# Decoder stack with SSD, short convolution, MLA, retention, memory attention and MLP

A Trainium2 kernel in Tile, and a series of changes to it. Each change is traced through the code, then its result is given.

`PLAN` lists weight blocks, and `run_stream` walks their subs: each row group of a weight block is loaded into a `raw` tile, split into `hi` and `lo` float32r parts by ScalarE and VectorE, and multiplied on TensorE into a two-bank tile of `psg`. When a job's last sub is emitted, its `post` generator is spawned as a task, and `step_tasks` advances the tasks between subs, so evacuation, norms, convolutions and attention are interleaved with the stream. Activations live in `Feat` objects, pairs of high and low parts in tiles of tag `u`, and `drive` holds a sub back until its k-tiles are in `done`. Python state (`L0`, `L1`, `RT`, `kv`, `free_banks`) fixes the order in which tasks emit instructions, while Tile derives semaphores and slots from the accesses to each tile. Tags `u` and `h` have 29 and 13 slots, and four PSUM banks of tag `b` serve the tasks.

## The inputs

The reference program's inputs, by name, type and shape:

~~~text
x: float32 [1, 256, 2048]
mem: float32 [1, 256, 2048]
positions: int32 [1, 256]
mem_norm_w: float32 [2048]
norm0_w: float32 [2048]
w_in0: float32 [2048, 10272]
sc_conv_w: float32 [3, 1024]
ssd_conv_w: float32 [4, 3072]
ssd_conv_b: float32 [3072]
ssd_dt_bias: float32 [32]
ssd_a_log: float32 [32]
ssd_d: float32 [32]
ssd_norm_w: float32 [2048]
mem_k0: float32 [2048, 512]
mem_v0: float32 [2048, 512]
w_out0: float32 [3584, 2048]
norm1_w: float32 [2048]
w_in1: float32 [2048, 4416]
mla_q_norm_w: float32 [768]
mla_kv_norm_w: float32 [512]
mla_w_uq: float32 [768, 3072]
mla_w_ukv: float32 [512, 4096]
mem_k1: float32 [2048, 512]
mem_v1: float32 [2048, 512]
w_out1: float32 [2560, 2048]
final_norm_w: float32 [2048]
norm1_2: float32 [1, 2048]
norm2_2: float32 [1, 2048]
final_norm_2: float32 [2048]
ret_w_in_2: float32 [1, 2048, 12288]
ret_gn_gain_2: float32 [1, 8, 512]
ret_w_out_2: float32 [1, 4096, 2048]
gdn_w_in_2: float32 [0, 2048, 8224]
gdn_conv_w_2: float32 [0, 4, 6144]
gdn_a_log_2: float32 [0, 16]
gdn_dt_bias_2: float32 [0, 16]
gdn_norm_gain_2: float32 [0, 128]
gdn_w_out_2: float32 [0, 2048, 2048]
gla_w_in_2: float32 [0, 2048, 6160]
gla_w_gate_up_2: float32 [0, 16, 1024]
gla_gate_bias_2: float32 [0, 1024]
gla_norm_gain_2: float32 [0, 4, 512]
gla_w_out_2: float32 [0, 2048, 2048]
lru_w_in_2: float32 [0, 2048, 4096]
lru_conv_w_2: float32 [0, 4, 2048]
lru_conv_b_2: float32 [0, 2048]
lru_w_rgate_2: float32 [0, 16, 128, 128]
lru_b_rgate_2: float32 [0, 16, 128]
lru_w_igate_2: float32 [0, 16, 128, 128]
lru_b_igate_2: float32 [0, 16, 128]
lru_lambda_2: float32 [0, 2048]
lru_w_out_2: float32 [0, 2048, 2048]
mlp_w_up_2: float32 [1, 2048, 8192]
mlp_w_down_2: float32 [1, 8192, 2048]
~~~

## The kernel

This version passes the check below. Parts that the changes do not touch are left out, as marked.

~~~python
import numpy as np
import concourse.bass as bass
import concourse.tile as tile
from concourse import mybir
from concourse._compat import with_exitstack
F32 = mybir.dt.float32
F32R = mybir.dt.float32r
I32 = mybir.dt.int32
AF = mybir.ActivationFunctionType
ALU = mybir.AluOpType
AX = mybir.AxisListType
PSUM = bass.MemoryType.PSUM
D = 2048
T = 256
EPS = 1e-6
N_UNIT = 29
N_HALF = 13
N_SPLIT = 4
AHEAD = 2
MLP_PARTS = (6, 5, 5)
def rows(n, k0=0):
    return [(k0 + k, min(4, n - k)) for k in range(0, n, 4)]
def make_plan():
    plan = []
    def put(key, w, groups, c0, n=512, cols=None):
        plan.append((key, w, groups, np.arange(c0, c0 + n) if cols is None else cols))
    def put_a(key, w, c0, which=(0, 1)):
        for i in which:
            put(key + (i,), w, [(0, 8), (8, 8)], c0 + i * 256, 256)
    k16 = rows(16)
    put(("mv", 0), "mem_v0", [(0, 1), (1, 1), (2, 2)] + rows(12, 4), 0)
    put_a(("mk", 0), "mem_k0", 0)
    put(("mv", 1), "mem_v1", k16, 0)
    put_a(("mk", 1), "mem_k1", 0)
    for i in range(3):
        put(("dtm", i), "w_in0", k16, 9216 + i * 352, 352)
    put_a(("B",), "w_in0", 8192)
    put_a(("C",), "w_in0", 8704)
    for g in range(4):
        put_a(("xs", g), "w_in0", 6144 + g * 512)
        put_a(("sz", g), "w_in0", 4096 + g * 512)
    for j in range(2):
        for what, c0 in (("c", 1024), ("v", 2048), ("z", 3072), ("b", 0)):
            put_a(("sc", what, j), "w_in0", c0 + j * 512)
    for cb in range(4):
        put(("out0", cb), "w_out0", rows(4, 24) + rows(16, 8) + rows(8), cb * 512)
    for j in range(2):
        put(("cq", j), "w_in1", k16, j * 384, 384)
    for j in range(2):
        put(("ck", j), "w_in1", k16, 768 + j * 288, 288)
    put_a(("mq",), "w_in1", 3392)
    put_a(("mz",), "w_in1", 3904)
    r = np.arange(128)
    for pr in range(8):
        b = pr * 384
        put(("uq", pr), "mla_w_uq", rows(6), 0,
            cols=np.concatenate([b + r, b + 192 + r, b + 128 + r[:64], b + 320 + r[:64]]))
        b = pr * 512
        put(("ukv", pr), "mla_w_ukv", rows(4), 0,
            cols=np.concatenate([b + r, b + 256 + r, b + 128 + r, b + 384 + r]))
        put_a(("zc", pr // 2), "w_in1", 1344 + pr // 2 * 512, (pr % 2,))
    for cb in range(4):
        put(("out1", cb), "w_out1", [(16, 4)] + rows(16), cb * 512)
    def ret_pair(pr):
        put_a(("q", pr), "ret_w_in_2", pr * 512)
        put_a(("k", pr), "ret_w_in_2", 2048 + pr * 512)
        for h in (2 * pr, 2 * pr + 1):
            put(("v", h), "ret_w_in_2", k16, 4096 + h * 512)
            put(("g", h), "ret_w_in_2", k16, 8192 + h * 512)
    def ret_out(pr):
        for cb in range(4):
            put(("rout", pr, cb), "ret_w_out_2", rows(8, pr * 8), cb * 512)
# ... lines 73 to 78 left out
    for i, n in enumerate(MLP_PARTS):
        for j in range(j0, j0 + n):
            put_a(("up", j), "mlp_w_up_2", j * 512)
        for cb in range(4):
            put(("down", i, cb), "mlp_w_down_2", rows(4 * n, 4 * j0), cb * 512)
        j0 += n
    return plan
PLAN = make_plan()
VECS = [("mem_norm_w", 16), ("norm0_w", 16), ("norm1_w", 16), ("final_norm_w", 16), ("norm1_2", 16),
        ("norm2_2", 16), ("ssd_norm_w", 16), ("mla_q_norm_w", 6), ("mla_kv_norm_w", 4),
        ("sc_conv_w", 24), ("ssd_conv_w", 96), ("ssd_conv_b", 24), ("ret_gn_gain_2", 32)]
NVEC = sum(n for _, n in VECS)
# ... lines 91 to 93 left out
    def __init__(self, ap):
        self.ap = ap
@with_exitstack
def block_kernel(ctx, tc, a, out):
    nc = tc.nc
    wraw = ctx.enter_context(tc.tile_pool(name="wraw", bufs=3))
    wsp = ctx.enter_context(tc.tile_pool(name="wsp", bufs=N_SPLIT))
    cst = ctx.enter_context(tc.tile_pool(name="cst", bufs=1))
    unit = ctx.enter_context(tc.tile_pool(name="unit", bufs=N_UNIT))
    half = ctx.enter_context(tc.tile_pool(name="half", bufs=N_HALF))
    tiny = ctx.enter_context(tc.tile_pool(name="tiny", bufs=24))
    psg = ctx.enter_context(tc.tile_pool(name="psg", bufs=2, space=PSUM))
    psb = ctx.enter_context(tc.tile_pool(name="psb", bufs=4, space=PSUM))
    serial = [0]
    free_banks = [4]
    def nm(s):
        serial[0] += 1
        return f"{s}_{serial[0]}"
    def U(shape, dt=F32, name="u"):
        return unit.tile(shape, dt, tag="u", name=nm(name))
    def H(shape, dt=F32, name="h"):
        return half.tile(shape, dt, tag="h", name=nm(name))
    def S(shape, name="s"):
        return tiny.tile(shape, F32, tag="t", name=nm(name))
    def C(shape, name, dt=F32):
        return cst.tile(shape, dt, name=name)
    def bank(shape, name):
        while free_banks[0] == 0:
            yield
        free_banks[0] -= 1
        return psb.tile(shape, F32, tag="b", name=nm(name))
    def rel():
        free_banks[0] += 1
    def wait(n):
        for _ in range(n):
            yield
    def tt(o, x, y, op):
        nc.vector.tensor_tensor(o, x, y, op)
# ... lines 132 to 136 left out
    def stt(o, x, s, y, o1, o2):
        nc.vector.scalar_tensor_tensor(o, x, s, y, o1, o2)
    def act(o, x, f, **kw):
        nc.scalar.activation(o, x, f, **kw)
    def mm(o, l, r, start, stop=True):
        nc.tensor.matmul(o, l, r, start=start, stop=stop, skip_group_check=True)
    def flat(ap):
        n = "abcd"[:ap.ndim - 1]
        return ap.rearrange(f"p {' '.join(n)} -> p ({' '.join(n)})")
    def split_to(hi, lo, x):
        nc.scalar.copy(hi, x)
        tt(lo, x, hi.bitcast(F32), ALU.subtract)
# ... lines 149 to 167 left out
    def col(name, i):
        return pv[:, voff[name] + i:voff[name] + i + 1]
# ... lines 170 to 178 left out
    class Feat:
# ... lines 180 to 183 left out
        def alloc(self, u, nk=4):
            for k in range(0, nk, 2):
                self.t[u * 2 + k // 2] = U([128, 2, 2, 256], F32R, self.name)
        def hi(self, kt, n=1):
            t = self.t[kt // 2]
            return t[:, kt % 2, 0, :] if n == 1 else t[:, :, 0, :]
        def lo(self, kt, n=1):
            t = self.t[kt // 2]
            return t[:, kt % 2, 1, :] if n == 1 else t[:, :, 1, :]
        def both(self, kt):
            return self.t[kt // 2][:, kt % 2, :, :].rearrange("p a c -> p (a c)")
        def mark(self, u, k0=0, n=4):
            self.done.update(u * 4 + k for k in range(k0, k0 + n))
        def write(self, kt, src, n=1):
            split_to(self.hi(kt, n), self.lo(kt, n), src)
        def write_scaled(self, kt, n, src, w):
            for k in range(n):
                act(self.hi(kt + k), src(k), AF.Copy, scale=w(k))
            for k in range(n):
                stt(self.lo(kt + k), src(k), w(k), self.hi(kt + k).bitcast(F32), ALU.mult, ALU.subtract)
    def lay_a(nf):
        def f(ps):
            return [("A", ps[:, i, :], (i * 128, (i + 1) * 128), i, 0) for i in range(nf)]
        return f
    def lay_uq(ps):
        v = flat(ps)
        return [("A3", v[:, i * 256:(i + 1) * 256], (i * 128, (i + 1) * 128), i // 2, 0) for i in range(3)]
    def lay_b(ncols):
        def f(ps):
            return [("B", ps[:, t, 0:ncols], (0, ncols), t, t) for t in range(2)]
        return f
    def lay_ukv(ps):
        return ([("A3", ps[:, 0, h * 256:(h + 1) * 256], (h * 128, h * 128 + 128), 0, 0) for h in range(2)]
                + [("B", ps[:, 1, t * 256:(t + 1) * 256], (256, 512), 1, t) for t in range(2)])
    halves = {}
    def merged(post):
        def make(key, i):
            def f(ps):
                low = H([128, 2, 256], F32, "low")
                nc.scalar.copy(low, ps[:, :, 256:512])
                yield
                if key not in halves:
                    halves[key] = [U([128, 4, 256], F32, "blk"), 0]
                u = halves[key][0]
                tt(u[:, 2 * i:2 * i + 2, :], ps[:, :, 0:256], low, ALU.add)
                halves[key][1] += 1
                if halves[key][1] == 2:
                    halves.pop(key)
                    yield
                    yield from post(u)
            return f
        return make
    def add_job(entry, x, layout, post):
# ... lines 237 to 241 left out
        for gi, (k0, nk) in enumerate(groups):
# ... lines 243 to 247 left out
            for s0 in range(0, nk, step):
                s = Job()
                s.job, s.gi, s.k0, s.nk, s.s0, s.src = job, gi, k0, nk, s0, src
                s.n = min(step, nk - s0)
                s.first = gi == 0 and s0 == 0
                s.last = gi == len(groups) - 1 and s0 + s.n >= nk
                subs.append(s)
        by_key[key] = job
    def emit_dma(m):
        s = subs[m]
        if m in pre_dma:
            pre_dma[m]()
        if s.s0 == 0:
            raw = wraw.tile([128, 2048], F32, tag="raw", name=nm("raw"))
            v = raw[:, 0:s.nk * s.job.ncols]
            (nc.scalar if m == 3 else nc.sync).dma_start(v, s.src)
            raws[(s.job.key, s.gi)] = v.rearrange("p (k c) -> p k c", c=s.job.ncols)
    def emit_split(m):
        s = subs[m]
        n, nc_ = s.n, s.job.ncols
        src = raws[(s.job.key, s.gi)][:, s.s0:s.s0 + n, :]
        hi = wsp.tile([128, 1024], F32R, tag="hi", name=nm("hi"))
        lo = wsp.tile([128, 1024], F32R, tag="lo", name=nm("lo"))
        hv_ = hi[:, 0:n * nc_].rearrange("p (k c) -> p k c", c=nc_)
        lv_ = lo[:, 0:n * nc_].rearrange("p (k c) -> p k c", c=nc_)
        split_to(hv_, lv_, src)
        splits[m] = (hv_, lv_)
    def emit_mm(m, only=None):
        s = subs[m]
        job = s.job
        if s.first and job.ps is None:
            job.ps = psg.tile([128, 2, 512], F32, tag="g", name=nm("g"))
        hv_, lv_ = splits[m]
        for k in range(s.n):
            kt = s.k0 + s.s0 + k
            xh, xl, xb = job.x.hi(kt), job.x.lo(kt), job.x.both(kt)
            for kind, dst, (c0, c1), bk, t in job.layout(job.ps):
                if only is not None and t != only:
                    continue
                wh, wl = hv_[:, k, c0:c1], lv_[:, k, c0:c1]
                if kind == "A":
                    trio = ((dst, wh, xb), (dst[:, 0:256], wl, xh))
                elif kind == "A3":
                    trio = ((dst, wh, xh), (dst, wh, xl), (dst, wl, xh))
                else:
                    sh, sl = xh[:, t * 128:t * 128 + 128], xl[:, t * 128:t * 128 + 128]
                    trio = ((dst, sh, wh), (dst, sh, wl), (dst, sl, wh))
                for d, l, r in trio:
                    mm(d, l, r, start=bk not in job.started, stop=False)
                    job.started.add(bk)
    def spawn(gen):
        tasks.append(gen)
    def step_tasks():
        for g in list(tasks):
# ... lines 302 to 305 left out
    def run_stream():
        n = len(subs)
        at = {"dma": 0, "split": 0}
        def dma_to(limit):
            while at["dma"] < n and at["dma"] <= limit:
                emit_dma(at["dma"])
                at["dma"] += 1
        def drive(cond):
            guard = 0
            while not cond():
                step_tasks()
                guard += 1
                assert guard < 3000, "stuck"
        for m, s in enumerate(subs):
            if s.first and s.job.key in hooks:
                hooks[s.job.key]()
            while at["split"] < n and at["split"] <= m + (min(AHEAD, m) if m < n - 4 else 3):
                dma_to(at["split"])
                emit_split(at["split"])
                at["split"] += 1
            dma_to(min(at["split"] + 3, m + 3))
            drive(lambda: all(k in s.job.x.done for k in range(s.k0 + s.s0, s.k0 + s.s0 + s.n)))
            if m < n - 2:
                emit_mm(m)
                del splits[m]
                if s.last:
                    spawn(s.job.post(s.job.ps))
                step_tasks()
        for t in range(2):
            for m in (n - 2, n - 1):
                emit_mm(m, only=t)
            final_rows(subs[-1].job.ps, t)
        drive(lambda: not tasks)
    def evac_tr(feat, u, kp, ps, wcol):
        feat.write_scaled(u * 4 + kp, 2, lambda k: ps[:, k, :], lambda k: wcol(kp + k))
        feat.mark(u, kp, 2)
    def tr_block(src, feat, u, wcol, nk=4):
        feat.alloc(u, nk)
        held = []
        for kp in range(0, nk, 2):
            ps = yield from bank([128, 2, 256], "tr")
            for i in range(2):
                for t in range(2):
                    nc.tensor.transpose(ps[:, i, t * 128:(t + 1) * 128], src(t, kp + i), ident)
            held.append((kp, ps))
        yield
        for kp, ps in held:
            evac_tr(feat, u, kp, ps, wcol)
            rel()
    def tr_plain(dst, src):
        held = []
        for hp in range(2):
            ps = yield from bank([128, 2, 256], "trp")
            for i in range(2):
                for t in range(2):
                    h = hp * 2 + i
                    nc.tensor.transpose(ps[:, i, t * 128:(t + 1) * 128], src[:, t, h * 128:(h + 1) * 128], ident)
            held.append(ps)
        yield
        for hp in range(2):
            nc.scalar.copy(dst[:, hp * 2:hp * 2 + 2, :], held[hp])
            rel()
    def ssq(dst, src):
        junk = H(list(src.shape), F32, "junk")
        act(junk, src, AF.Square, accum_out=dst)
    def rstd_from(dst, sums, n, ncols):
        v = S([128, ncols])
        ts(v, sums, 1.0 / n, EPS, ALU.mult, ALU.add)
        nc.gpsimd.tensor_tensor(dst, v, mhalf[:, 0:ncols], ALU.pow)
    def token_stats(idx, cb, u):
        for t in range(2):
            ssq(part[:, idx, t, cb:cb + 1], u[:, t, :])
    def finish_stats(idx, slot, n, ncb=4):
        sm = S([128, 2])
        nc.vector.tensor_reduce(sm, part[:, idx, :, 0:ncb], AX.X, ALU.add)
        rstd_from(stat[:, slot, :], sm, n, 2)
    def bcast_rows(dst, rstd):
        ps = yield from bank([128, 256], "bc")
        for t in range(2):
            mm(ps[:, t * 128:(t + 1) * 128], rstd[:, t:t + 1].to_broadcast([128, 128]), ident, start=(t == 0))
        yield
        nc.scalar.copy(dst, ps)
        rel()
    def feat_rstd(dst, sqs, n):
        acc = sqs[0]
        for s in sqs[1:]:
            nc.gpsimd.tensor_tensor(acc, acc, s, ALU.add)
            yield
        nc.gpsimd.tensor_tensor(acc[:, 0:2, :], acc[:, 0:2, :], acc[:, 2:4, :], ALU.add)
        nc.gpsimd.tensor_tensor(acc[:, 0, :], acc[:, 0, :], acc[:, 1, :], ALU.add)
        yield
        yield
        ps = yield from bank([128, 2, 128], "fs")
        for t in range(2):
            mm(ps[:, t, :], acc[:, 0, t * 128:(t + 1) * 128], ones, start=(t == 0))
        yield
        rstd_from(dst, ps[:, :, 0], n, 2)
        rel()
        yield
    def three(dst, l, r, started, last=False):
        for i, (x, y) in enumerate(((l[0], r[0]), (l[0], r[1]), (l[1], r[0]))):
            mm(dst, x, y, start=(i == 0 and not started), stop=(last and i == 2))
    def parts(src, name):
        w = H([128, 2, 256], F32R, name)
        dst = [w[:, i, :] if src.ndim == 2 else w[:, i, :].rearrange("p (k c) -> p k c", c=128) for i in range(2)]
        nc.scalar.copy(dst[0], src)
        yield
        tt(dst[1], src, dst[0].bitcast(F32), ALU.subtract)
        return w[:, 0, :], w[:, 1, :]
    def mem_head(h, q, kT, v, mzs, feat, u, cnt):
        qp = yield from parts(q[:, h, :], "mqp")
        kp = yield from parts(kT[:, h, :], "mkp")
        yield
        ps = yield from bank([128, 2, 256], "ma.s")
        for t in range(2):
            three(ps[:, t, :], [x[:, t * 128:(t + 1) * 128] for x in qp], kp, t > 0, True)
        yield
        sc = 128 ** -0.5
        mx, nmx, sm, ri = S([128, 2]), S([128, 2]), S([128, 2]), S([128, 2])
        nc.vector.tensor_reduce(mx, ps, AX.X, ALU.max)
        ts(nmx, mx, -sc, None, ALU.mult)
        yield
        p = H([128, 2, 256], F32, "p")
        for t in range(2):
            act(p[:, t, :], ps[:, t, :], AF.Exp, bias=nmx[:, t:t + 1], scale=sc, accum_out=sm[:, t:t + 1])
        rel()
        yield
        nc.vector.reciprocal(ri, sm)
        for t in range(2):
            ts(p[:, t, :], p[:, t, :], ri[:, t:t + 1], None, ALU.mult)
        yield
        ps2 = yield from bank([128, 2, 256], "ma.t")
        for k in range(2):
            for t in range(2):
                nc.tensor.transpose(ps2[:, k, t * 128:(t + 1) * 128], p[:, t, k * 128:(k + 1) * 128], ident)
        yield
        ph, pl = H([128, 2, 256], F32R, "ph"), H([128, 2, 256], F32R, "pl")
        nc.scalar.copy(ph, ps2)
        yield
        tt(pl, ps2, ph.bitcast(F32), ALU.subtract)
        rel()
        vp = yield from parts(v[:, :, h * 128:(h + 1) * 128], "mvp")
        yield
        ps3 = yield from bank([128, 256], "ma.o")
        for k in range(2):
            three(ps3, [x[:, k * 128:(k + 1) * 128] for x in vp], (ph[:, k, :], pl[:, k, :]), k > 0, k == 1)
        yield
        y = p[:, 0, :]
        tt(y, ps3, mzs[:, h, :], ALU.mult)
        rel()
        yield
        feat.write(u * 4 + h, y)
        feat.mark(u, h, 1)
        cnt.append(h)
    def mem_attention(qT, kT, v, mzs, feat, u):
        feat.alloc(u)
        cnt = []
        for h in range(4):
            spawn(mem_head(h, qT, kT, v, mzs, feat, u, cnt))
            yield from wait(7)
        while len(cnt) < 4:
            yield
    xres = {}
    memt, h0, y0, h1 = Feat("mem"), Feat("h0"), Feat("y0"), Feat("h1")
    cqT, ckT, y1, h2 = Feat("cq"), Feat("ck"), Feat("y1"), Feat("h2")
    yr, h3, hid = Feat("yr"), Feat("h3"), Feat("hid")
    memu, kv, L0, L1, RT = {}, {}, {}, {}, {}
    def load_t(src, u, name):
        t = U([128, 4, 256], F32, name)
        nc.sync.dma_start(flat(t), src[u])
        return t
    def start():
        nc.scalar.dma_start(pv, a["c_vec"])
        memu[0] = U([128, 4, 256], F32, "mem")
        def load_mem(u, lo, hi, eng=nc.sync):
            if u not in memu:
                memu[u] = U([128, 4, 256], F32, "mem")
            eng.dma_start(flat(memu[u])[:, lo:hi], a["mem"][u][:, lo:hi])
        pre_dma[0] = lambda: load_mem(0, 0, 256)
        pre_dma[1] = lambda: load_mem(0, 256, 512)
        pre_dma[2] = lambda: load_mem(0, 512, 1024)
        for u in range(1, 4):
            pre_dma[2 * u + 1] = lambda u=u: load_mem(u, 0, 1024, nc.scalar)
        nc.vector.memset(ones, 1.0)
        nc.gpsimd.memset(mhalf, -0.5)
        spawn(prep_mem())
        spawn(setup())
        spawn(prep_x())
    def setup():
        yield
        nc.scalar.dma_start(flat(sq), a["c_sq"][:, 0:384])
        trs = H([128, 128], F32, "trs")
        nc.scalar.dma_start(trs, a["c_sq"][:, 384:512])
        nc.scalar.dma_start(invf, a["c_inv"])
        for i, n in enumerate(("ssd_dt_bias", "ssd_a_log", "ssd_d")):
            nc.scalar.dma_start(hv[:, i, :], a[n].partition_broadcast(128))
        yield from wait(4)
        nc.vector.tensor_copy(trs_r, trs)
        dv = hv[:, 2, :].rearrange("p (f two) -> p f two", two=2)
        nc.gpsimd.tensor_copy(dcol[0:64, :], dv[0:64, :, 0])
        nc.gpsimd.tensor_copy(dcol[64:128, :], dv[64:128, :, 1])
        o1, o2 = voff["final_norm_w"], voff["norm1_2"]
        nc.gpsimd.tensor_tensor(cw, pv[:, o1:o1 + 16], pv[:, o2:o2 + 16], ALU.mult)
    def prep_mem():
        sqs = []
        for u in range(4):
            memt.alloc(u)
            for kp, nk in ((0, 1), (1, 1), (2, 2)) if u == 0 else ((0, 2), (2, 2)):
                memt.write_scaled(u * 4 + kp, nk, lambda k: memu[u][:, kp + k, :],
                                  lambda k: col("mem_norm_w", u * 4 + kp + k))
                memt.mark(u, kp, nk)
                yield
            s = U([128, 4, 256], F32, "msq")
            act(s, memu.pop(u), AF.Square)
            sqs.append(s)
        yield from feat_rstd(stat[:, RM, :], sqs, D)
        rbm = H([128, 256], F32, "rbm")
        yield from bcast_rows(rbm, stat[:, RM, :])
        L0["rbm"] = rbm
    def prep_x():
        yield from wait(4)
        xu, sqs = [], []
        for u in range(4):
            xu.append(load_t(a["xt"], u, "xt"))
            yield from wait(2)
            s = U([128, 4, 256], F32, "xsq")
            act(s, xu[u], AF.Square)
            sqs.append(s)
        r0 = S([128, 2])
        yield from feat_rstd(r0, sqs, D)
        rb0 = H([128, 256], F32, "rb0")
        yield from bcast_rows(rb0, r0)
        yield
        for u in range(4):
            tt(xu[u], xu[u], rb0.unsqueeze(1).to_broadcast([128, 4, 256]), ALU.mult)
            yield
            h0.alloc(u)
            for kp in (0, 2):
                h0.write_scaled(u * 4 + kp, 2, lambda k: xu[u][:, kp + k, :],
                                lambda k: col("norm0_w", u * 4 + kp + k))
                yield
            h0.mark(u)
    def post_mv(i):
        def f(ps):
            u = U([128, 2, 512], F32, "v")
            nc.scalar.copy(u, ps)
            while "rbm" not in L0:
                yield
            for t in range(2):
                ts(u[:, t, :], u[:, t, :], stat[:, RM, t:t + 1], None, ALU.mult)
            kv["v", i] = u
            yield
        return f
    def post_mk(i):
        def f(ps):
            while "rbm" not in L0:
                yield
            kT = U([128, 4, 256], F32, "kT")
            tt(kT, ps, L0["rbm"].unsqueeze(1).to_broadcast([128, 4, 256]), ALU.mult)
            kv["k", i] = kT
            yield
        return f
    def rope_tables():
        tab = U([128, 3, 256], F32, "tab")
        L1["tab"] = tab
        posi = H([128, 256], I32, "posi")
        nc.sync.dma_start(posi, a["positions"][0].partition_broadcast(128))
        yield from wait(4)
        ang, kf, kh, r = (H([128, 256], F32, "rt") for _ in range(4))
        nc.vector.tensor_copy(ang, posi)
        ts(ang, ang, invf[:, 0:1], None, ALU.mult)
        yield
        big = float(1.5 * 2 ** 23)
        ts(kf, ang, float(np.float32(1.0 / (2 * np.pi))), None, ALU.mult)
        ts(kf, kf, big, None, ALU.add)
        ts(kf, kf, big, None, ALU.subtract)
        yield
        bigh = float(1.5 * 2 ** 35)
        ts(kh, kf, bigh, None, ALU.add)
        ts(kh, kh, bigh, None, ALU.subtract)
        tt(kf, kf, kh, ALU.subtract)
        yield
        rest = 2 * np.pi
# ... lines 589 to 613 left out
    def post_dtm(i):
        def f(ps):
            if i == 0:
                L0["mq"] = U([128, 2, 512], F32, "mq")
                L0["mz"] = U([128, 2, 512], F32, "mz")
                raw = H([128, 2, 32], F32, "dtr")
                nc.vector.tensor_copy(raw, ps[:, :, 0:32])
                nc.scalar.copy(L0["mq"][:, :, 0:320], ps[:, :, 32:352])
                spawn(dt_task(raw))
                yield
            elif i == 1:
                nc.scalar.copy(L0["mq"][:, :, 320:512], ps[:, :, 0:192])
                act(L0["mz"][:, :, 0:160], ps[:, :, 192:352], AF.Silu)
                yield
                L0["qT"] = U([128, 4, 256], F32, "qT")
                yield from tr_plain(L0["qT"], L0.pop("mq"))
            else:
                act(L0["mz"][:, :, 160:512], ps[:, :, 0:352], AF.Silu)
                yield
                zT = U([128, 4, 256], F32, "zT")
                yield from tr_plain(zT, L0.pop("mz"))
                yield
                yield from mem_attention(L0.pop("qT"), kv.pop(("k", 0)), kv.pop(("v", 0)), zT, y0, 6)
        return f
    def dt_task(raw):
        z, u, w, m, d = (H([128, 2, 32], F32, "dt") for _ in range(5))
        for t in range(2):
            tt(z[:, t, :], raw[:, t, :], dtb, ALU.add)
        yield
        act(u, z, AF.Abs)
        act(u, u, AF.Exp, scale=-1.0)
        act(aneg, aneg, AF.Exp)
        yield
        ts(w, u, 1.0, None, ALU.add)
        yield
        act(m, w, AF.Ln)
        yield
        ts(w, w, -1.0, None, ALU.add)
        ts(d, w, 0.0, None, ALU.is_equal)
        tt(w, w, d, ALU.add)
        nc.vector.reciprocal(w, w)
        yield
        tt(w, w, m, ALU.mult)
        tt(w, w, d, ALU.add)
        tt(w, w, u, ALU.mult)
        stt(dts, z, 0.0, w, ALU.max, ALU.add)
        yield
        for t in range(2):
# ... lines 662 to 664 left out
        ps = yield from bank([128, 32], "sfx")
        mm(ps, trs_r.bitcast(F32), da[:, 0, :], start=True)
        yield
        act(sfx, ps, AF.Exp)
        rel()
    def conv(src, dst, wname, bname, nw, K, f0):
        for f in range(4):
            full = col(wname, (K - 1) * nw + f0 + f)
            act(dst[:, f, :], src[:, f, :], AF.Identity, scale=full,
                bias=0.0 if bname is None else col(bname, f0 + f))
        yield
        for f in range(4):
            for s in range(1, K):
                stt(dst[:, f, s:], src[:, f, 0:256 - s], col(wname, (K - 1 - s) * nw + f0 + f), dst[:, f, s:],
                    ALU.mult, ALU.add)
            if f % 2:
                yield
    def post_conv(key, f0):
        def f(ps):
            u = U([128, 4, 256], F32, "xbc")
            yield from conv(ps, u, "ssd_conv_w", "ssd_conv_b", 24, 4, f0)
            act(u, u, AF.Silu)
            L0[key] = u
        return f
    def post_sz(g):
        def f(ps):
            act(ps, ps, AF.Silu)
            L0["sz", g] = ps
            yield
            yield from ssd_group(g)
        return f
    def ssd_seg(g, hh, t, cb, segs):
        b = g * 8 + hh * 4
        rs = []
        for src in (dah, dal):
            r = H([128, 4, 128], F32R, "rhs")
            nc.gpsimd.tensor_tensor(
                r, tri.unsqueeze(1).to_broadcast([128, 4, 128]),
                src.bitcast(F32)[:, t, b:b + 4].unsqueeze(2).to_broadcast([128, 4, 128]), ALU.mult)
            rs.append(r)
            yield
        ps = yield from bank([128, 512], "seg")
        for i, r in enumerate(rs):
            mm(ps, trs_r, flat(r), start=(i == 0), stop=(i == 1))
        yield
        e = H([128, 4, 128], F32, "e")
        act(flat(e), ps, AF.Exp)
        rel()
        yield
        tt(e, e, cb[:, 0 if t == 0 else 2, :].unsqueeze(1).to_broadcast([128, 4, 128]), ALU.mult)
        segs[hh, t] = e
    def ssd_group(g):
        xs, sz, Bt, Ct = L0.pop(("xs", g)), L0.pop(("sz", g)), L0["B"], L0["C"]
        hs = slice(g * 8, g * 8 + 8)
        ps = yield from bank([128, 3, 128], "cb")
        mm(flat(ps)[:, 0:256], Bt[:, g, 0:128], Ct[:, g, :], start=True)
        mm(flat(ps)[:, 256:384], Bt[:, g, 128:256], Ct[:, g, 128:256], start=False)
        yield
        cb = H([128, 3, 128], F32, "cb")
# ... lines 724 to 804 left out
        def f(u):
            if what == "c":
                L0["c"] = u
            elif what == "v":
                tt(u, u, L0.pop("c"), ALU.mult)
                yield
                cv = U([128, 4, 256], F32, "scv")
                yield from conv(u, cv, "sc_conv_w", None, 8, 3, j * 4)
                L0["cv"] = cv
            elif what == "z":
                act(u, u, AF.Silu)
                yield
                cv = L0.pop("cv")
                tt(cv, cv, u, ALU.mult)
                L0["cz"] = cv
            else:
                cz = L0.pop("cz")
                tt(cz, u, cz, ALU.mult)
                yield
                y0.alloc(j)
                for fp in (0, 2):
                    y0.write(j * 4 + fp, cz[:, fp:fp + 2, :], 2)
                y0.mark(j)
            yield
        return f
    def post_res(cb, idx, feat, wcol, fin):
        def f(ps):
            x = xres[cb]
            for t in range(2):
                tt(x[:, t, :], x[:, t, :], ps[:, t, :], ALU.add)
            yield
            yield from tr_block(lambda t, k: x[:, t, k * 128:(k + 1) * 128], feat, cb, wcol)
            token_stats(idx, cb, x)
            if cb == 3:
                yield
                fin()
# ... lines 841 to 856 left out
        def f(ps):
            while "r1" not in L1:
                yield
            if j == 0:
                for t in range(2):
                    L1["cq", t] = U([128, 768], F32, "cq")
            for t in range(2):
                act(L1["cq", t][:, j * 384:(j + 1) * 384], ps[:, t, 0:384], AF.Copy, scale=stat[:, R1, t:t + 1])
            for t in range(2):
                ssq(part[:, 3, t, j:j + 1], L1["cq", t][:, j * 384:(j + 1) * 384])
            yield
            if j == 1:
                finish_stats(3, RQ, 768, 2)
                yield
                for t in range(2):
                    ts(L1["cq", t], L1["cq", t], stat[:, RQ, t:t + 1], None, ALU.mult)
                yield
                for u, nk in ((0, 4), (1, 2)):
                    yield from tr_block(
                        lambda t, k, u=u: L1["cq", t][:, (u * 4 + k) * 128:(u * 4 + k + 1) * 128],
                        cqT, u, lambda k, u=u: col("mla_q_norm_w", u * 4 + k), nk)
                for t in range(2):
                    L1.pop(("cq", t))
        return f
    def post_ck(j):
        def f(ps):
            if j == 0:
                for t in range(2):
                    L1["ck", t] = U([128, 576], F32, "ck")
            for t in range(2):
                act(L1["ck", t][:, j * 288:(j + 1) * 288], ps[:, t, 0:288], AF.Copy, scale=stat[:, R1, t:t + 1])
            w = 288 if j == 0 else 224
            for t in range(2):
                ssq(part[:, 4, t, j:j + 1], L1["ck", t][:, j * 288:j * 288 + w])
            yield
            if j == 1:
                ck = [L1.pop(("ck", t)) for t in range(2)]
                finish_stats(4, RK, 512, 2)
                kr = H([128, 2, 2, 64], F32, "kr")
                for t in range(2):
                    for d in range(2):
                        nc.gpsimd.tensor_copy(kr[:, t, d, :], ck[t][:, 512:576])
                yield
                for t in range(2):
                    ts(ck[t][:, 0:512], ck[t][:, 0:512], stat[:, RK, t:t + 1], None, ALU.mult)
                p2 = yield from bank([128, 256], "krT")
                for t in range(2):
                    nc.tensor.transpose(p2[:, t * 128:(t + 1) * 128], flat(kr[:, t, :, :]), ident)
                yield
                krT = H([128, 256], F32, "krT")
                nc.scalar.copy(krT, p2)
                rel()
                yield
                while "rope" not in L1:
                    yield
                yield from tr_block(lambda t, k: ck[t][:, k * 128:(k + 1) * 128], ckT, 0,
                                    lambda k: col("mla_kv_norm_w", k))
                tmp = H([128, 256], F32, "tmp")
                swap_mul(tmp, krT)
                tt(krT, krT, L1["tab"][:, 0, :], ALU.mult)
                tt(krT, krT, tmp, ALU.add)
                nc.scalar.copy(ks[:, 0, :], krT)
                yield
                for i in range(2):
                    d, z = slice(i * 64, i * 64 + 64), slice(64 - i * 64, 128 - i * 64)
                    tt(ks[d, 1 + i, :], krT[d, :], ks.bitcast(F32)[d, 0, :], ALU.subtract)
                    ts(ks[z, 1 + i, :], krT[z, :], 0.0, None, ALU.mult)
                L1["krope"] = True
        return f
    def post_z1(key, fn):
        def f(ps):
            while "rb1" not in L1:
                yield
            u = ps
            tt(u, u, L1["tab"][:, 2, :].unsqueeze(1).to_broadcast([128, 4, 256]), ALU.mult)
            yield
            if fn:
                act(u, u, AF.Silu)
            L1[key] = u
            if key == ("mz",):
                yield
                yield from mem_attention(L1.pop(("mq",)), kv.pop(("k", 1)), kv.pop(("v", 1)), L1.pop(("mz",)), y1, 4)
        return f
    def swap_mul(dst, src):
        for i in range(4):
            d, s = i * 32, (i ^ 1) * 32
            tt(dst[d:d + 32, :], src[s:s + 32, :], L1["tab"][s:s + 32, 1, :], ALU.mult)
    def post_uq(pr):
        def f(ps):
            v = flat(ps)
            vq = v[:, 0:512].rearrange("p (h c) -> p h c", c=256)
            qx = H([128, 2, 256], F32, "qx")
            q0, xr = qx[:, 0, :].rearrange("p (h c) -> p h c", c=128), qx[:, 1, :]
            nc.scalar.copy(q0, vq[:, :, 0:128])
            q1 = H([128, 2, 2, 128], F32R, "q1")
            nc.scalar.copy(q1[:, 0, :, :], vq[:, :, 128:256])
            swap_mul(xr, v[:, 512:768])
            tt(v[:, 512:768], v[:, 512:768], L1["tab"][:, 0, :], ALU.mult)
            yield
            tt(q1[:, 1, :, :], vq[:, :, 128:256], q1.bitcast(F32)[:, 0, :, :], ALU.subtract)
            tt(xr, v[:, 512:768], xr, ALU.add)
            qs = H([128, 2, 256], F32R, "qs")
            yield
            for d in range(2):
                m, o_ = slice(d * 64, d * 64 + 64), slice(64 - d * 64, 128 - d * 64)
                nc.scalar.copy(qs[m, d, :], xr[m, :])
            yield
            for d in range(2):
                m, o_ = slice(d * 64, d * 64 + 64), slice(64 - d * 64, 128 - d * 64)
                tt(qs[o_, d, :], xr[m, :], qs.bitcast(F32)[m, d, :], ALU.subtract)
            L1["q", pr] = (q0, q1, qs)
        return f
    def post_ukv(pr):
        def f(ps):
            vk = ps[:, 0, :].rearrange("p (h c) -> p h c", c=256)
            kk = U([128, 2, 2, 256], F32R, "kk")
            nc.scalar.copy(kk[:, 0, :, :], vk)
            vv = H([128, 2, 256], F32R, "vv")
            nc.scalar.copy(vv[:, 0, :], ps[:, 1, 0:256])
            kv1 = H([128, 2, 256], F32, "kv1")
            k0, v1 = kv1[:, 0, :].rearrange("p (h c) -> p h c", c=128), kv1[:, 1, :]
            nc.scalar.copy(k0, vk[:, :, 0:128])
            nc.scalar.copy(v1, ps[:, 1, 256:512])
            yield
            tt(kk[:, 1, :, :], vk, kk.bitcast(F32)[:, 0, :, :], ALU.subtract)
            tt(vv[:, 1, :], ps[:, 1, 0:256], vv.bitcast(F32)[:, 0, :], ALU.subtract)
            while ("q", pr) not in L1 or "krope" not in L1:
                yield
            yield
            qs = L1.pop(("q", pr))
            spawn(attend(pr, 0, qs, kk, vv, k0, v1))
            yield from wait(3)
            spawn(attend(pr, 1, qs, kk, vv, k0, v1))
        return f
    def attend(pr, h, q, kk, vv, k0, v1):
        sc = 192 ** -0.5
        q0, q1, qs = q
        cols = ((0, 128), (256, 512))
        dst = ((0, 128), (128, 384))
        s = yield from bank([128, 512], "at.s")
        mm(s[:, 0:128], q0[:, h, :], k0[:, h, :], start=True)
        for t in range(2):
            for k_ in (ks[:, 0, :], ks[:, 1 + h, :]):
                mm(s[:, t * 256:(t + 1) * 256], qs[:, h, t * 128:(t + 1) * 128], k_, start=False)
        three(s[:, 256:512], (q1[:, 0, h, :], q1[:, 1, h, :]), (kk[:, 0, h, :], kk[:, 1, h, :]), True, True)
        yield
        for c0 in (0, 384):
            tt(s[:, c0:c0 + 128], s[:, c0:c0 + 128], cmask, ALU.add)
        mx, nmx, sm, ri = S([128, 2]), S([128, 2]), S([128, 2]), S([128, 2])
        for t, (c0, c1) in enumerate(cols):
            nc.vector.tensor_reduce(mx[:, t:t + 1], s[:, c0:c1], AX.X, ALU.max)
        ts(nmx, mx, -sc, None, ALU.mult)
# ... lines 1009 to 1074 left out
        def f(ps):
            while "rot" not in RT:
                yield
            rot2 = RT["rot"]
            u = U([128, 2, 2, 256], F32, key)
            v = ps.rearrange("p (h e) c -> p h e c", e=2)
            cs = rot2[:, 0, :].unsqueeze(1).to_broadcast([128, 2, 256])
            sn = rot2[:, 1, :].unsqueeze(1).to_broadcast([128, 2, 256])
            t1 = H([128, 2, 256], F32, "t1")
            tt(t1, v[:, :, 1, :], sn, ALU.mult)
            tt(u[:, :, 0, :], v[:, :, 0, :], cs, ALU.mult)
            tt(u[:, :, 0, :], u[:, :, 0, :], t1, ALU.subtract)
            yield
            tt(t1, v[:, :, 1, :], cs, ALU.mult)
            tt(u[:, :, 1, :], v[:, :, 0, :], sn, ALU.mult)
            tt(u[:, :, 1, :], u[:, :, 1, :], t1, ALU.add)
            RT[key, pr] = u
        return f
    def post_v(h):
        def f(ps):
            vh, vl = U([128, 2, 512], F32R, "vh"), U([128, 2, 512], F32R, "vl")
            for t in range(2):
                act(vh[:, t, :], ps[:, t, :], AF.Copy, scale=stat[:, R2, t:t + 1])
            yield
            for t in range(2):
                stt(vl[:, t, :], ps[:, t, :], stat[:, R2, t:t + 1], vh.bitcast(F32)[:, t, :],
                    ALU.mult, ALU.subtract)
            yield
            yield from ret_head(h, vh, vl)
        return f
    def post_g(h):
        def f(ps):
            u = U([128, 2, 512], F32, "g")
            for t in range(2):
                act(u[:, t, :], ps[:, t, :], AF.Silu, scale=stat[:, R2, t:t + 1])
            RT["g", h] = u
            yield
# ... lines 1112 to 1161 left out
        def f(ps):
            for t in range(2):
                tt(xres[cb][:, t, :], xres[cb][:, t, :], ps[:, t, :], ALU.add)
            yield
# ... lines 1166 to 1176 left out
        def f(r):
            act(r, r, AF.Relu)
            yield
            tt(r, r, r, ALU.mult)
            yield
            hid.alloc(j)
            for kp in (0, 2):
                hid.write(j * 4 + kp, r[:, kp:kp + 2, :], 2)
            hid.mark(j)
# ... lines 1186 to 1188 left out
    def add_down(cb, ps, t):
        stt(xres[cb][:, t, :], ps[:, t, :], r3sq[:, t:t + 1], xres[cb][:, t, :], ALU.mult, ALU.add)
    def gain(cb, t):
        return fw2[cb // 2][:, (cb % 2) * 512:(cb % 2) * 512 + 512]
    def post_down(part_i, cb):
        def f(ps):
            for t in range(2):
                add_down(cb, ps, t)
            yield
            if part_i == last_part:
                token_stats(0, cb, xres[cb])
                yield
                for t in range(2):
                    xw[cb, t] = H([128, 512], F32, "xw")
                    tt(xw[cb, t], xres[cb][:, t, :], gain(cb, t), ALU.mult)
                yield
# ... lines 1205 to 1226 left out
    def vec4(name, cb):
        return lambda k: col(name, cb * 4 + k)
# ... lines 1229 to 1287 left out
_PLAIN = ["x", "positions", "ssd_dt_bias", "ssd_a_log", "ssd_d", "final_norm_w", "final_norm_2"]
# ... lines 1289 to 1327 left out
def kernel(**inputs):
# ... lines 1329 to 1333 left out
    for name, v in lay_out(inputs).items():
        arrays[f"in_{name}_dram"] = v
        aps[name] = nc.dram_tensor(f"in_{name}_dram", v.shape, mybir.dt.from_np(v.dtype), kind="ExternalInput").ap()
    out = nc.dram_tensor("out_0_dram", (1, T, D), F32, kind="ExternalOutput").ap()
# ... lines 1338 to 1342 left out
~~~

## The check

Each version is built for the chip and then run in the instruction-level simulator with its race detector on. The run must end, and the outputs must be finite and agree with the reference within bounds. A version can fail by a data race (a PSUM bank conflict among them), a semaphore race, a deadlock, NaN or inf, wrong values, a read of memory that it has not written, or a refusal by the build. The simulator fills memory that was never written with NaN and refuses most reads of bytes that still belong to an earlier tile. Tile gives a tile its slot at its first write; tiles of one tag take their slots in the order in which the code first writes them, while other ready work may be reordered; a deadlock over slots is found when the kernel is built.

## Change 1, to the kernel above

~~~diff
--- before.py
+++ after.py
@@ -537,14 +537,14 @@
         yield from bcast_rows(rb0, r0)
         yield
         for u in range(4):
-            tt(xu[u], xu[u], rb0.unsqueeze(1).to_broadcast([128, 4, 256]), ALU.mult)
-            yield
             h0.alloc(u)
             for kp in (0, 2):
+                tt(xu[u][:, kp:kp + 2, :], xu[u][:, kp:kp + 2, :], rb0.unsqueeze(1).to_broadcast([128, 2, 256]),
+                   ALU.mult)
                 h0.write_scaled(u * 4 + kp, 2, lambda k: xu[u][:, kp + k, :],
                                 lambda k: col("norm0_w", u * 4 + kp + k))
-                yield
-            h0.mark(u)
+                h0.mark(u, kp, 2)
+                yield
     def post_mv(i):
         def f(ps):
             u = U([128, 2, 512], F32, "v")
@@ -673,12 +673,12 @@
             act(dst[:, f, :], src[:, f, :], AF.Identity, scale=full,
                 bias=0.0 if bname is None else col(bname, f0 + f))
         yield
-        for f in range(4):
-            for s in range(1, K):
+        for s in range(1, K):
+            for f in range(4):
                 stt(dst[:, f, s:], src[:, f, 0:256 - s], col(wname, (K - 1 - s) * nw + f0 + f), dst[:, f, s:],
                     ALU.mult, ALU.add)
-            if f % 2:
-                yield
+                if f % 2:
+                    yield
     def post_conv(key, f0):
         def f(ps):
             u = U([128, 4, 256], F32, "xbc")
~~~

The change scales `xu[u]` by `rb0`, writes `h0` and marks it two k-tiles at a time, and makes the tap loop the outer loop of `conv`, with a yield after every second feature. Two things are to be checked: whether each `h0.mark(u, kp, 2)` follows the writes of exactly those k-tiles, and whether every `L0` entry built through `conv` is set before a later task pops it.

`h0.alloc(u)` makes the two tiles for k-tiles `u * 4` to `u * 4 + 3`. With `kp` 0 and 2, `tt` scales rows `kp:kp + 2`, so each row meets `rb0` once. `write_scaled(u * 4 + kp, 2, ...)` calls its lambdas at once on those rows and emits high and low parts; `h0.mark(u, kp, 2)` then adds exactly these two indices to `done`. No yield lies between, and `drive` admits a matmul only on `done`, so Tile sees the writes before the reads.

In `conv` every feature still adds taps 1 to K - 1 in rising order, into a `dst` separate from `src`. Let the sub that spawns a block's second half be step 1. For K = 4 the six yields put `L0[key] = u` in step 10; for K = 3 the four put `L0["cv"] = cv` in step 9. A sub takes at most four k-tiles of 256 columns, since `hi` has 1024, so the following `sz` or `"z"` block's second half is spawned 8 subs later or more. It pops in its own step 4, which is step 12 or later. `B` and `C` precede every `xs` in the plan. For K = 4 the source of `conv` is now read until step 9 instead of step 5 and keeps its slot longer, but the taps make no new tile.

Verdict: it passes the check.

Result: the version passed the check.

## Change 2, on top of change 1

This one passes the check and is taken as given; later changes start from it.

~~~diff
--- before.py
+++ after.py
@@ -13,8 +13,8 @@
 D = 2048
 T = 256
 EPS = 1e-6
-N_UNIT = 29
-N_HALF = 13
+N_UNIT = 28
+N_HALF = 15
 N_SPLIT = 4
 AHEAD = 2
 MLP_PARTS = (6, 5, 5)
@@ -260,7 +260,7 @@
         if s.s0 == 0:
             raw = wraw.tile([128, 2048], F32, tag="raw", name=nm("raw"))
             v = raw[:, 0:s.nk * s.job.ncols]
-            (nc.scalar if m == 3 else nc.sync).dma_start(v, s.src)
+            nc.sync.dma_start(v, s.src)
             raws[(s.job.key, s.gi)] = v.rearrange("p (k c) -> p k c", c=s.job.ncols)
     def emit_split(m):
         s = subs[m]
@@ -386,11 +386,13 @@
         yield
         nc.scalar.copy(dst, ps)
         rel()
+    def add_up(acc, s):
+        if acc:
+            nc.gpsimd.tensor_tensor(acc[0], acc[0], s, ALU.add)
+        else:
+            acc.append(s)
     def feat_rstd(dst, sqs, n):
         acc = sqs[0]
-        for s in sqs[1:]:
-            nc.gpsimd.tensor_tensor(acc, acc, s, ALU.add)
-            yield
         nc.gpsimd.tensor_tensor(acc[:, 0:2, :], acc[:, 0:2, :], acc[:, 2:4, :], ALU.add)
         nc.gpsimd.tensor_tensor(acc[:, 0, :], acc[:, 0, :], acc[:, 1, :], ALU.add)
         yield
@@ -485,20 +487,21 @@
         pre_dma[1] = lambda: load_mem(0, 256, 512)
         pre_dma[2] = lambda: load_mem(0, 512, 1024)
         for u in range(1, 4):
-            pre_dma[2 * u + 1] = lambda u=u: load_mem(u, 0, 1024, nc.scalar)
+            pre_dma[2 * u + 1] = lambda u=u: load_mem(u, 0, 1024)
         nc.vector.memset(ones, 1.0)
         nc.gpsimd.memset(mhalf, -0.5)
         spawn(prep_mem())
         spawn(setup())
         spawn(prep_x())
     def setup():
-        yield
-        nc.scalar.dma_start(flat(sq), a["c_sq"][:, 0:384])
+        yield from wait(5)
+        nc.sync.dma_start(pv[:, 16:], a["c_vec"][:, 16:])
+        nc.sync.dma_start(flat(sq), a["c_sq"][:, 0:384])
         trs = H([128, 128], F32, "trs")
-        nc.scalar.dma_start(trs, a["c_sq"][:, 384:512])
-        nc.scalar.dma_start(invf, a["c_inv"])
+        nc.sync.dma_start(trs, a["c_sq"][:, 384:512])
+        nc.sync.dma_start(invf, a["c_inv"])
         for i, n in enumerate(("ssd_dt_bias", "ssd_a_log", "ssd_d")):
-            nc.scalar.dma_start(hv[:, i, :], a[n].partition_broadcast(128))
+            nc.sync.dma_start(hv[:, i, :], a[n].partition_broadcast(128))
         yield from wait(4)
         nc.vector.tensor_copy(trs_r, trs)
         dv = hv[:, 2, :].rearrange("p (f two) -> p f two", two=2)
@@ -517,20 +520,20 @@
                 yield
             s = U([128, 4, 256], F32, "msq")
             act(s, memu.pop(u), AF.Square)
-            sqs.append(s)
+            add_up(sqs, s)
         yield from feat_rstd(stat[:, RM, :], sqs, D)
         rbm = H([128, 256], F32, "rbm")
         yield from bcast_rows(rbm, stat[:, RM, :])
         L0["rbm"] = rbm
     def prep_x():
-        yield from wait(4)
+        yield from wait(7)
         xu, sqs = [], []
         for u in range(4):
             xu.append(load_t(a["xt"], u, "xt"))
             yield from wait(2)
             s = U([128, 4, 256], F32, "xsq")
             act(s, xu[u], AF.Square)
-            sqs.append(s)
+            add_up(sqs, s)
         r0 = S([128, 2])
         yield from feat_rstd(r0, sqs, D)
         rb0 = H([128, 256], F32, "rb0")
~~~

## Change 3, on top of change 2

~~~diff
--- before.py
+++ after.py
@@ -260,7 +260,7 @@
         if s.s0 == 0:
             raw = wraw.tile([128, 2048], F32, tag="raw", name=nm("raw"))
             v = raw[:, 0:s.nk * s.job.ncols]
-            nc.sync.dma_start(v, s.src)
+            (nc.scalar if m == 3 else nc.sync).dma_start(v, s.src)
             raws[(s.job.key, s.gi)] = v.rearrange("p (k c) -> p k c", c=s.job.ncols)
     def emit_split(m):
         s = subs[m]
@@ -386,13 +386,11 @@
         yield
         nc.scalar.copy(dst, ps)
         rel()
-    def add_up(acc, s):
-        if acc:
-            nc.gpsimd.tensor_tensor(acc[0], acc[0], s, ALU.add)
-        else:
-            acc.append(s)
     def feat_rstd(dst, sqs, n):
         acc = sqs[0]
+        for s in sqs[1:]:
+            nc.gpsimd.tensor_tensor(acc, acc, s, ALU.add)
+            yield
         nc.gpsimd.tensor_tensor(acc[:, 0:2, :], acc[:, 0:2, :], acc[:, 2:4, :], ALU.add)
         nc.gpsimd.tensor_tensor(acc[:, 0, :], acc[:, 0, :], acc[:, 1, :], ALU.add)
         yield
@@ -487,7 +485,7 @@
         pre_dma[1] = lambda: load_mem(0, 256, 512)
         pre_dma[2] = lambda: load_mem(0, 512, 1024)
         for u in range(1, 4):
-            pre_dma[2 * u + 1] = lambda u=u: load_mem(u, 0, 1024)
+            pre_dma[2 * u + 1] = lambda u=u: load_mem(u, 0, 1024, nc.scalar)
         nc.vector.memset(ones, 1.0)
         nc.gpsimd.memset(mhalf, -0.5)
         spawn(prep_mem())
@@ -520,7 +518,7 @@
                 yield
             s = U([128, 4, 256], F32, "msq")
             act(s, memu.pop(u), AF.Square)
-            add_up(sqs, s)
+            sqs.append(s)
         yield from feat_rstd(stat[:, RM, :], sqs, D)
         rbm = H([128, 256], F32, "rbm")
         yield from bcast_rows(rbm, stat[:, RM, :])
@@ -533,7 +531,7 @@
             yield from wait(2)
             s = U([128, 4, 256], F32, "xsq")
             act(s, xu[u], AF.Square)
-            add_up(sqs, s)
+            sqs.append(s)
         r0 = S([128, 2])
         yield from feat_rstd(r0, sqs, D)
         rb0 = H([128, 256], F32, "rb0")
~~~

The change restores the summing loop in `feat_rstd` and the `sqs.append(s)` calls, returns some loads to `nc.scalar`, and keeps `N_UNIT` at 28 and the later starts of `setup` and `prep_x`. Two things are to be checked: whether the two loads that write `pv[:, 16:]` are ordered with each other and with its readers, and whether 28 slots of tag `u` hold all `msq` and `xsq` tiles beside the other live tiles.

`start` writes all of `pv` on `nc.scalar` before any task is spawned; `setup` writes `pv[:, 16:]` from the same columns on `nc.sync` in step 6. The Trainium skill's page "DMA: Bandwidth & Descriptors" states that queues do not order two DMAs, while a wait on the first one's completion semaphore does; Tile tracks the write after write and places that wait. Before step 6 only `prep_mem` reads `pv`, for `mem_norm_w`. `cw` reads in step 10 and `norm0_w` in step 25, behind both writes.

Of tag `u`, `mem` takes 4 tiles, `memt` 8, `msq` 4, `xt` 4 and `xsq` 4: 24. The first `mv` and `mk` jobs add `v`, `blk` and `kT`: 27 of 28 with nothing released. `prep_x` reads its squares last in step 21; `h0` is first written in step 25, and the second `mv` job's `v` comes in step 26. By then `mem`, `msq` and `xsq` have no access left. `memt` 8, `xt` 4, `h0` 8 and five tiles from the `mv` and `mk` jobs make 25.

Verdict: it passes the check.

Result: the version passed the check.

## Change 4, on top of change 2

~~~diff
--- before.py
+++ after.py
@@ -260,7 +260,7 @@
         if s.s0 == 0:
             raw = wraw.tile([128, 2048], F32, tag="raw", name=nm("raw"))
             v = raw[:, 0:s.nk * s.job.ncols]
-            nc.sync.dma_start(v, s.src)
+            (nc.scalar if m == 3 else nc.sync).dma_start(v, s.src)
             raws[(s.job.key, s.gi)] = v.rearrange("p (k c) -> p k c", c=s.job.ncols)
     def emit_split(m):
         s = subs[m]
@@ -477,12 +477,12 @@
         nc.sync.dma_start(flat(t), src[u])
         return t
     def start():
-        nc.scalar.dma_start(pv, a["c_vec"])
+        nc.sync.dma_start(pv[:, 0:16], a["c_vec"][:, 0:16])
         memu[0] = U([128, 4, 256], F32, "mem")
-        def load_mem(u, lo, hi, eng=nc.sync):
+        def load_mem(u, lo, hi):
             if u not in memu:
                 memu[u] = U([128, 4, 256], F32, "mem")
-            eng.dma_start(flat(memu[u])[:, lo:hi], a["mem"][u][:, lo:hi])
+            nc.sync.dma_start(flat(memu[u])[:, lo:hi], a["mem"][u][:, lo:hi])
         pre_dma[0] = lambda: load_mem(0, 0, 256)
         pre_dma[1] = lambda: load_mem(0, 256, 512)
         pre_dma[2] = lambda: load_mem(0, 512, 1024)
@@ -494,14 +494,13 @@
         spawn(setup())
         spawn(prep_x())
     def setup():
-        yield from wait(5)
-        nc.sync.dma_start(pv[:, 16:], a["c_vec"][:, 16:])
-        nc.sync.dma_start(flat(sq), a["c_sq"][:, 0:384])
+        yield
+        nc.scalar.dma_start(flat(sq), a["c_sq"][:, 0:384])
         trs = H([128, 128], F32, "trs")
-        nc.sync.dma_start(trs, a["c_sq"][:, 384:512])
-        nc.sync.dma_start(invf, a["c_inv"])
+        nc.scalar.dma_start(trs, a["c_sq"][:, 384:512])
+        nc.scalar.dma_start(invf, a["c_inv"])
         for i, n in enumerate(("ssd_dt_bias", "ssd_a_log", "ssd_d")):
-            nc.sync.dma_start(hv[:, i, :], a[n].partition_broadcast(128))
+            nc.scalar.dma_start(hv[:, i, :], a[n].partition_broadcast(128))
         yield from wait(4)
         nc.vector.tensor_copy(trs_r, trs)
         dv = hv[:, 2, :].rearrange("p (f two) -> p f two", two=2)
@@ -520,7 +519,7 @@
                 yield
             s = U([128, 4, 256], F32, "msq")
             act(s, memu.pop(u), AF.Square)
-            add_up(sqs, s)
+            sqs.append(s)
         yield from feat_rstd(stat[:, RM, :], sqs, D)
         rbm = H([128, 256], F32, "rbm")
         yield from bcast_rows(rbm, stat[:, RM, :])
~~~

The change loads `pv[:, 0:16]` in `start`, drops the `pv[:, 16:]` load from `setup`, returns the other `setup` loads to `nc.scalar` at an earlier step, and has `prep_mem` append each `s` to `sqs`. Two things are to be checked: whether every column of `pv` read through `col` or `cw` has been written, and whether `feat_rstd` receives in `sqs[0]` the sum over all four memory units.

`start` now writes `pv[:, 0:16]` only, and `setup` has lost its write of `pv[:, 16:]`; no other printed line writes `pv`. `VECS` opens with `("mem_norm_w", 16)` and its counts add up to 298, so 282 columns are never written. `prep_mem` reads `mem_norm_w`, which is covered. `setup` issues its loads in step 2 and, after `wait(4)`, in step 6 emits `nc.gpsimd.tensor_tensor(cw, pv[:, o1:o1 + 16], pv[:, o2:o2 + 16], ALU.mult)`, which reads `final_norm_w` and `norm1_2`. Those columns have no writer, so there is nothing to wait for, and unwritten bytes of `pv` are read. Whatever those bytes hold would serve as norm weights.

In the version it starts from, `feat_rstd` has no summing loop and `add_up` does the sum. `prep_mem` now appends four tiles, so `sqs[0]` covers 512 of 2048 features and `stat[:, RM, :]` comes out too large. This second fault gives finite numbers that only the comparison of outputs exposes; the read of `pv` stops the run before that.

Verdict: it reads memory that it has not written, or goes out of bounds.

Result: the version read memory that it had not written, or went out of bounds.

~~~text
RuntimeError: Attempt to read data for sbuf tensor pv_83 (id: 10) accessed memory that's uninitialized
~~~
